# A change to a kernel

A Trainium2 kernel in Tile for eight cores. Each change is traced through the code before it is run; then its result is given, and at the end why.

## The inputs

From the reference program:

~~~python
D_MODEL = 1024
BATCH = 1
SEQ = 2048
DEPTH = 1
GRID_W = 64
CTX_LEN = 256
POOL_WIDTH = 512
POOL_WINDOWS = (2, 4, 8, 16)
POOL_GROUPS = len(POOL_WINDOWS)
POOL_GROUP_DIM = POOL_WIDTH // POOL_GROUPS
MLSTM_HEADS = 4
QK_HEAD_DIM = 64
V_HEAD_DIM = 128
QK_WIDTH = MLSTM_HEADS * QK_HEAD_DIM
MLSTM_WIDTH = MLSTM_HEADS * V_HEAD_DIM
N_GATES = 4 * MLSTM_HEADS
MIX_WIDTH = POOL_WIDTH + MLSTM_WIDTH
IN_WIDTH = POOL_WIDTH + 2 * QK_WIDTH + 2 * MLSTM_WIDTH + N_GATES
CONV_W = 3
CHUNK = 64
D_FF = -(-8 * D_MODEL // (3 * 256)) * 256
EPS = 1e-6
kernel_name = 'hybrid_pool_mlstm_dit_block'
_drawn_inputs = setup_float32
def setup_float32(seed: int = 0) -> dict:
    key = jax.random.key(0)
    ks = jax.random.split(key, 20)
    f32 = jnp.float32
    nrm = lambda k, shape, s: jax.random.normal(k, shape, f32) * s
    gate_i = nrm(ks[7], (DEPTH, 2 * MLSTM_HEADS), 0.1)
    gate_f = 3.0 + 3.0 * jax.random.uniform(ks[8], (DEPTH, 2 * MLSTM_HEADS), f32)
    return {
        'x': nrm(ks[0], (BATCH, SEQ, D_MODEL), 1.0),
        'c': nrm(ks[1], (BATCH, D_MODEL), 1.0),
        'ctx': nrm(ks[2], (BATCH, CTX_LEN, D_MODEL), 1.0),
        'c_ctx': nrm(ks[3], (D_MODEL,), 1.0),
        'w_ada': nrm(ks[4], (DEPTH, D_MODEL, 6 * D_MODEL), D_MODEL ** -0.5),
        'b_ada': nrm(ks[5], (DEPTH, 6 * D_MODEL), 0.02),
        'norm1': 1.0 + nrm(ks[6], (DEPTH, D_MODEL), 0.02),
        'w_in': nrm(ks[9], (DEPTH, D_MODEL, IN_WIDTH), D_MODEL ** -0.5),
        'conv_qk': nrm(ks[10], (DEPTH, CONV_W, 2 * QK_WIDTH), CONV_W ** -0.5),
        'gate_bias': jnp.concatenate([gate_i, gate_f], axis=-1),
        'pool_w': nrm(ks[11], (DEPTH, POOL_GROUPS, POOL_GROUP_DIM, POOL_GROUP_DIM), POOL_GROUP_DIM ** -0.5),
        'pool_scale': 1.0 + nrm(ks[12], (DEPTH, POOL_WIDTH), 0.02),
        'head_norm': 1.0 + nrm(ks[13], (DEPTH, MLSTM_WIDTH), 0.02),
        'w_out': nrm(ks[14], (DEPTH, MIX_WIDTH, D_MODEL), MIX_WIDTH ** -0.5),
        'norm2': 1.0 + nrm(ks[15], (DEPTH, D_MODEL), 0.02),
        'w_up': nrm(ks[16], (DEPTH, D_MODEL, 2 * D_FF), D_MODEL ** -0.5),
        'w_down': nrm(ks[17], (DEPTH, D_FF, D_MODEL), D_FF ** -0.5),
        'norm_f': 1.0 + nrm(ks[18], (D_MODEL,), 0.02),
    }
def setup_float32(seed=0):
    import zlib
    import numpy as np
    out = dict(_drawn_inputs(seed))
    spreads = {}
    factors = {'ctx': 22.919,
     'c_ctx': 11.539,
     'norm1': 5.38,
     'pool_scale': 6.681,
     'head_norm': 64.0,
     'norm2': 14.811,
     'norm_f': 8.294}
    for name, (base, spread) in spreads.items():
        noise = np.random.default_rng([zlib.crc32(name.encode()), seed]).standard_normal(out[name].shape)
        drawn = base * np.exp(spread * noise) if base else spread * noise
        out[name] = __import__('jax').numpy.asarray(drawn.astype(out[name].dtype))
    for name, factor in factors.items():
        out[name] = (out[name] * factor).astype(out[name].dtype)
    return out
def setup_inputs():
    return {k: jnp.asarray(v).astype(jnp.bfloat16) for k, v in setup_float32(0).items()}
~~~

## The kernel

This version passes the check below. Parts that the changes do not touch are left out, as marked.

~~~python
import numpy as np
import ml_dtypes
import concourse.bass as bass
from concourse import mybir
from concourse.libnrt import ArmIdentity, PhysicalAddress, get_dma_mask_from_physical
F32 = mybir.dt.float32
BF = mybir.dt.bfloat16
AF = mybir.ActivationFunctionType
OP = mybir.AluOpType
AX = mybir.AxisListType
GROUPS = [list(range(8))]
EPS = 1e-6
# ... lines 13 to 17 left out
def _const_bf():
# ... lines 19 to 22 left out
    mb = np.where(s >= t, 0.0, 1.0e30)
# ... lines 24 to 68 left out
def kernel(tc, ins, outs):
    nc = tc.nc
    x, c, ctx, c_ctx = ins["x"], ins["c"], ins["ctx"], ins["c_ctx"]
    out = outs[0]
    wada = ins["w_ada"]
    pid = nc.partition_id()
# ... lines 75 to 78 left out
    LN8 = float(np.log(8.0))
    pers = tc.tile_pool(name="pers", bufs=1)
    wk_pool = tc.tile_pool(name="work", bufs=3)
    ps = tc.tile_pool(name="ps", bufs=6, space=bass.MemoryType.PSUM)
    mopool = tc.tile_pool(name="mo", bufs=2, space=bass.MemoryType.PSUM)
    wpool = tc.tile_pool(name="wup", bufs=1)
    with pers as P, wk_pool as W, ps as PS, mopool as MO, wpool as WP, \
            tc.manual_schedule(engines={mybir.EngineType.PE, mybir.EngineType.Activation, mybir.EngineType.DVE,
                                     mybir.EngineType.Pool}):
        def bank(shape=(128, 512), dt=F32):
            return PS.tile(list(shape), dt, tag="bank", name="bank")
        def mobank(shape=(128, 512), dt=F32):
            return MO.tile(list(shape), dt, tag="mo", name="mo")
        def rstd(ss, n, w, bias):
            r = W.tile([128, 8], F32, name="rstd")
            nc.scalar.activation(r[:, 0:w], ss, AF.Ln, scale=1.0 / n, bias=bias)
            nc.scalar.activation(r[:, 0:w], r[:, 0:w], AF.Exp, scale=-0.5)
            return r
        early = tc.tile_pool(name="early", bufs=1)
        with early as E:
# ... lines 99 to 103 left out
            ident, mask_f, mask_b = cbf[:, 0:128], cbf[:, 128:256], cbf[:, 256:384]
            xt = P.tile([128, 2, 1024], BF, name="xt")
            xt_src = x[0, bass.ds(pid * 256, 256), :].rearrange("(t p) d -> p t d", p=128)
            for t in range(2):
# ... lines 108 to 120 stand in the diff
            r0 = 0
            for src, n in rsrc:
                nc.gpsimd.dma_start(rows[r0:r0 + n, :], src.rearrange("(a b) -> a b", b=128))
                r0 += n
            nc.gpsimd.dma_start(rows[72:84, :], ins["conv_qk"][0].rearrange("j (a b) -> (j a) b", b=128))
            tab = P.tile([128, 96], F32, name="tab")
            nc.sync.dma_start(tab[:], tab_d[bass.ds(pid * 128, 128), :])
            win_src = ins["w_in"][0].rearrange("(k p) f -> p k f", p=128)
            def load_cols(tile, c0, n, step):
                for a in range(0, 8, step):
                    nc.sync.dma_start(tile[:, a:a + step], win_src[:, a:a + step, c0:c0 + n])
            wg = E.tile([128, 8, 16], BF, name="wg")
# ... lines 133 to 143 stand in the diff
            nc.sync.dma_start(cf[:], cf_d[:, :])
            id32 = cf[:]
            wv = E.tile([128, 8, 512], BF, name="wv", tag="V")
            load_cols(wv, 1024, 512, 1)
# ... lines 148 to 151 left out
            wa2_src = wada[0, :, bass.ds(pid * 512 + 2048, 512)].rearrange("(k p) f -> p k f", p=128)
# ... lines 153 to 156 left out
            wq = E.tile([128, 8, 256], BF, name="wq", tag="Q")
            load_cols(wq, 512, 256, 2)
# ... lines 159 to 172 left out
            wup = []
# ... lines 174 to 182 left out
            wz = W.tile([128, 512], BF, name="to", bufs=2)
# ... lines 184 to 189 left out
            epst = P.tile([128, 1], F32, name="epst")
# ... lines 191 to 201 left out
            mb = [E.tile([64, 2, 256], F32, name=f"mb{s}") for s in range(2)]
            ends = [E.tile([64, 2], F32, name=f"ends{s}") for s in range(2)]
# ... lines 204 to 208 left out
            vxc = E.tile([128, 2, 129], BF, name="vxc")
# ... lines 210 to 240 left out
            nc.scalar.copy(m1s[:], m1[:].rearrange("p a b -> p (a b)"))
            m1all = E.tile([128, 8, 4], F32, name="m1all")
            with tc.collective(replica_groups=GROUPS, shared_outs=[m1all[:]], sems=1) as cc:
                (rs,) = cc.sems
                inc = cc.remote_dma_broadcast_einops(m1all[:], m1s[:], remote_sem=rs, repeat="R p f -> S p R f")
                cc.wait_inc(rs, inc, acquire=[m1all[:]])
            tr_tile(txs, xn, 1)
            rp = bank((128, 100), BF)
            nc.tensor.transpose(rp[:, 84:100], xh[:], ident[0:16, 0:16])
            nc.tensor.transpose(rp[:, 0:84], rows[:], ident[0:84, 0:84])
            jh = W.tile([16, 128], BF, name="jh", bufs=1)
            sh = E.tile([16, 3], F32, name="sh")
            nc.scalar.activation(jh[:], xh[:], AF.Square, accum_out=sh[:, 2:3])
            par = P.tile([128, 100], F32, name="par")
            nc.vector.tensor_copy(par[:], rp[:])
# ... lines 256 to 262 stand in the diff
            convh = P.tile([128, 12], F32, name="convh")
            nc.vector.tensor_scalar(convh[:], par[:, 72:84], 0.5, None, OP.mult)
            for ty in range(2):
# ... lines 266 to 271 left out
            nc.gpsimd.memset(vxc[:, :, 128:129], 1.0)
            nc.gpsimd.memset(ones_bf[:], 1.0)
            md1 = E.tile([128, 16, 2], F32, name="md1")
            nc.vector.tensor_tensor(md1[:], m1all[:].rearrange("p r (f v) -> p (r f) v", v=2),
                                    badaT[:, 0:16].unsqueeze(2).to_broadcast([128, 16, 2]), OP.add)
            A1 = E.tile([128, 8, 2], F32, name="A1")
            nc.vector.scalar_tensor_tensor(A1[:], md1[:, 8:16, :], 1.0, n1T.unsqueeze(2).to_broadcast([128, 8, 2]), OP.add, OP.mult)
            B1 = md1[:, 0:8, :]
            hx = E.tile([128, 8, 258], BF, name="hx")
            hc = E.tile([128, 8, 256], BF, name="hc")
            def evac_h(txs_, dst, off, v, ks=range(8)):
                for k in ks:
                    src = txs_[k // 4][:, k % 4].rearrange("p a b -> p (a b)")
                    if k >= 4:
                        nc.scalar.activation(dst[:, k, off:off + 256], src, AF.Identity,
                                             scale=A1[:, k, v:v + 1], bias=B1[:, k, v:v + 1])
                    else:
                        nc.vector.tensor_scalar(dst[:, k, off:off + 256], src,
                                                A1[:, k, v:v + 1], B1[:, k, v:v + 1], OP.mult, OP.add)
            evac_h(txs, hx, 1, 0)
            ssc = E.tile([128, 2], F32, name="ssc")
# ... lines 293 to 298 stand in the diff
            nc.vector.tensor_tensor(hh[:], hh[:], A1[:, :, 0:1].to_broadcast([128, 8, 2]), OP.mult)
# ... lines 300 to 307 stand in the diff
                G = mobank((128, 256))
                for i, k in enumerate((0, 4, 1, 5, 2, 6, 3, 7)):
                    nc.tensor.matmul(G[:], wgp[:, k, :], hx[:, k, 1:257] if s == 0 else hc[:, k, :],
# ... lines 311 to 313 left out
            def gate_lf(G):
                F = G[0:64, :]
                sp = W.tile([64, 256], F32, name="sp", bufs=1)
                lf = W.tile([64, 256], F32, name="lf", bufs=1)
                nc.scalar.activation(sp[:], F, AF.Abs)
                nc.scalar.activation(sp[:], sp[:], AF.Exp, scale=-1.0)
                nc.scalar.activation(sp[:], sp[:], AF.Ln, bias=1.0)
                nc.vector.scalar_tensor_tensor(lf[:], F, 0.0, sp[:], OP.min, OP.subtract)
                return lf
            def gate_scan(s, G, lf, between=lambda: None):
                m_ = mb[s]
                for p0 in (0, 32):
                    if p0:
                        between()
                    def od(v):
                        return v if p0 == 0 else v[:, ::-1]
                    nc.vector.tensor_tensor_scan(od(m_[p0:p0 + 4, 1, :]), od(lf[p0:p0 + 4, :]), zr[p0:p0 + 4, :], 0.0, OP.add, OP.add)
                    nc.vector.tensor_tensor_scan(od(m_[p0:p0 + 4, 0, :]), od(lf[p0:p0 + 4, :]), od(G[64 + p0:68 + p0, :]), NEG, OP.add, OP.max)
                u = E.tile([64, 256], F32, name="u0") if s == 0 else W.tile([64, 256], F32, name="Ux", bufs=1)
                nc.vector.tensor_tensor(u[:], G[64:128, :], m_[:, 1, :], OP.subtract)
                for p0 in (0, 32):
                    e = 255 if p0 == 0 else 0
                    nc.vector.tensor_copy(ends[s][p0:p0 + 4, :], m_[p0:p0 + 4, :, e])
                nul = W.tile([64, 1], F32, name="nul")
# ... lines 338 to 344 stand in the diff
                n = len(rows_)
                cps = bank((128, 2 * n, 64))
                for i, src in enumerate(rows_):
                    for tt in range(2):
                        nc.tensor.transpose(cps[:, 2 * i + tt, :], src[:, tt * 128:(tt + 1) * 128], id32)
                cols = E.tile([128, 2 * n, 2, 4], F32, name=name)
                nc.vector.tensor_copy(cols[:], cps[:].rearrange("p s (d e) -> p s d e", d=2)[:, :, :, 0:4])
                return cols[:].rearrange("p s d h -> p s (d h)")
            kT = E.tile([128, 2, 256], BF, name="kT")
            qT = E.tile([128, 2, 256], BF, name="qT")
            kcT = E.tile([128, 256], BF, name="kcT")
            def mm_qk(w, pr):
                pq = bank((128, 258))
                for k in range(8):
                    nc.tensor.matmul(pq[:], w[:, k, pr * 128:pr * 128 + 128], hx[:, k, :], start=(k == 0), stop=(k == 7))
                return pq
            def conv_mid(pq, w1, w, halo):
                t3 = W.tile([128, 256], F32, name="t3", bufs=2)
                nc.scalar.activation(t3[:], pq[:, 1:257] if halo else pq[:, 0:256], AF.Copy, scale=w1)
                return t3
            def conv_rest(t3, pq, w0, w2, halo):
                if halo:
                    nc.vector.scalar_tensor_tensor(t3[:], pq[:, 0:256], w0, t3[:], OP.mult, OP.add)
                    nc.vector.scalar_tensor_tensor(t3[:], pq[:, 2:258], w2, t3[:], OP.mult, OP.add)
                else:
                    nc.vector.scalar_tensor_tensor(t3[:, 1:256], pq[:, 0:255], w0, t3[:, 1:256], OP.mult, OP.add)
                    nc.vector.scalar_tensor_tensor(t3[:, 0:255], pq[:, 1:256], w2, t3[:, 0:255], OP.mult, OP.add)
            def cw(j, blk):
                return convh[:, j * 4 + blk:j * 4 + blk + 1]
            def conv_tanh(t3):
                tn = W.tile([128, 256], F32, name="tn", bufs=2)
                nc.scalar.activation(tn[:], t3[:], AF.Tanh)
                return tn
            def conv_end(dst, t3, tn):
                nc.vector.scalar_tensor_tensor(dst, tn[:], 1.0, t3[:], OP.add, OP.mult)
# ... lines 380 to 385 left out
            kwc = E.tile([128, 128], BF, name="kwc")
            def k_tr():
                kps = []
                for tt in range(2):
                    kp = bank((128, 2, 128), BF)
                    for pr in range(2):
                        nc.tensor.transpose(kp[:, pr, :], kT[:, pr, tt * 128:(tt + 1) * 128], ident)
                    kps.append(kp)
                return kps
            def scaled_k(kps, wc):
                for tt in range(2):
                    for d in range(2):
                        nc.vector.tensor_tensor(
                            kw[:, tt, d, :].rearrange("p (h e) -> p h e", h=4),
                            kps[tt][:].rearrange("p a (b e) -> p (a b) e", b=2),
                            wc[:, tt, d * 4:d * 4 + 4].unsqueeze(2).to_broadcast([128, 4, 64]), OP.mult)
            def state(dst):
                for pr in range(2):
                    st = bank((128, 2, 129))
                    for d in range(2):
                        for hp in range(2):
                            h = pr * 2 + hp
                            for tt in range(2):
                                nc.tensor.matmul(st[hp * 64:(hp + 1) * 64, d, :], kw[:, tt, d, h * 64:(h + 1) * 64],
                                                 vx[:, tt, h, :], start=(tt == 0), stop=(tt == 1))
                    if pr == 0:
                        nc.vector.tensor_copy(dst[:, 0:258], st[:].rearrange("p a b -> p (a b)"))
                    else:
                        nc.scalar.copy(dst[:, 258:516], st[:].rearrange("p a b -> p (a b)"))
            so = E.tile([128, 2, 512], BF, name="so")
            def o_gate(t):
                op_ = bank()
                for k in range(8):
                    nc.tensor.matmul(op_[:], lhs(t, k), wo[:, k, :], start=(k == 0), stop=(k == 7))
                return op_
            def o_tanh(t, op_):
                tn = W.tile([128, 512], BF, name="to", bufs=2)
                nc.scalar.activation(tn[:], op_[:], AF.Tanh, scale=0.5)
                nc.gpsimd.tensor_scalar(so[:, t], tn[:], 0.5, 0.5, OP.mult, OP.add)
# ... lines 425 to 431 stand in the diff
                    nc.vector.tensor_scalar(ct[:, t], ct[:, t], rc[:, t:t + 1], None, OP.mult)
            ux, nulx = gate_scan(0, Gx, lfx, ctx_scale)
            eall = E.tile([64, 8, 2], F32, name="eall")
            with tc.collective(replica_groups=GROUPS, shared_outs=[eall[:]], sems=1, stream="en") as cc:
                (rs,) = cc.sems
                inc = cc.remote_dma_broadcast_einops(eall[:], ends[0][:], remote_sem=rs, repeat="R p f -> S p R f")
                cc.wait_inc(rs, inc, acquire=[eall[:]])
            t3k = [conv_mid(pks[pr], cw(1, 2 + pr), None, True) for pr in range(2)]
            proj_v(0)
# ... lines 441 to 448 stand in the diff
            Gc = gates(1)
            lfc = gate_lf(Gc)
            nc.scalar.preload_act_table_set("exp_and_others")
            tnk = [conv_tanh(t3k[pr]) for pr in range(2)]
            m2 = bank((128, 4))
# ... lines 454 to 459 left out
            m2all = E.tile([128, 8, 4], F32, name="m2all")
            with tc.collective(replica_groups=GROUPS, shared_outs=[m2all[:]], sems=1, stream="m2") as cc:
                (rs,) = cc.sems
                inc = cc.remote_dma_broadcast_einops(m2all[:], m2s[:], remote_sem=rs, repeat="R p f -> S p R f")
# ... lines 464 to 547 stand in the diff
            def gate_diag(o0, hf):
                dg = W.tile([128, 4, 128], BF, name="dg", bufs=2)
                col = md2[:, o0 + hf * 4:o0 + hf * 4 + 4]
                nc.gpsimd.tensor_tensor(dg[:], ident.unsqueeze(1).to_broadcast([128, 4, 128]),
                                        col.unsqueeze(2).to_broadcast([128, 4, 128]), OP.mult)
                return dg
            def gate_row(dst, hf, dg):
                gp = bank()
                nc.tensor.matmul(gp[:], ones_bf[:], dg[:].rearrange("p a b -> p (a b)"), start=True, stop=True)
                nc.scalar.copy(dst[:, hf * 512:(hf + 1) * 512], gp[:])
            dgl = [gate_diag(0, hf) for hf in range(2)]
# ... lines 559 to 564 stand in the diff
            wjs = E.tile([128, 4, 9], F32, name="wjs")
            nc.scalar.copy(wjs[:], wps[:])
            dgs = E.tile([128, 4, 9, 128], BF, name="dgs", tag="A")
            def diag(i, eng):
                eng.tensor_tensor(dgs[:, i], ident.unsqueeze(1).to_broadcast([128, 9, 128]),
# ... lines 570 to 582 stand in the diff
            cst = E.tile([128, 129], BF, name="cst")
            nc.vector.tensor_copy(cst[:], stc[:])
            gcx = E.tile([128, 8, 129], BF, name="gcx")
            with tc.collective(replica_groups=GROUPS, shared_outs=[gcx[:]], sems=1, stream="cx") as cc:
# ... lines 587 to 593 stand in the diff
                rw = bank()
                for s in range(2):
                    nc.tensor.matmul(rw[:, s * 256:(s + 1) * 256], kT[hp * 64:hp * 64 + 64, pr, s * 128:(s + 1) * 128],
                                     qT[hp * 64:hp * 64 + 64, pr, :], start=True, stop=True)
                dl = []
                for d in range(2):
                    dps = bank((128, 384))
                    sel = ident[0:64, d * 32 + h:d * 32 + h + 1].to_broadcast([64, 128])
                    msk = mask_f if d == 0 else mask_b
                    spec = [(0, 0, 256, 0), (256, 128, 256, 256)] if d == 0 else [(0, 0, 128, 0), (128, 0, 256, 256)]
                    for c0, a, b, mc in spec:
                        nc.tensor.matmul(dps[:, c0:c0 + b - a], sel, Mr[:, a:b], start=True, stop=False)
                        nc.tensor.matmul(dps[:, mc:mc + 128], ident, msk, start=False, stop=True)
# ... lines 607 to 632 left out
            def pool_band(gi):
                dp = mobank((128, 256))
                for t in range(2):
                    nc.tensor.matmul(dp[:, t * 128:(t + 1) * 128], pu[:, t, gi * 128:(gi + 1) * 128],
                                     cbf[:, (3 + gi) * 128:(4 + gi) * 128], start=True, stop=True)
                ds_ = W.tile([128, 256], BF, name="ds_", bufs=2)
                nc.vector.tensor_copy(ds_[:], dp[:])
                return ds_
# ... lines 641 to 661 left out
            def att_out(t, h):
                pr = h // 2
                nl = bank((128, 2, 129))
# ... lines 665 to 668 left out
                for d in range(2):
                    for i, (s, c0) in enumerate(parts[d]):
                        nc.tensor.matmul(nl[:, d, :], Pts[:, h, d, c0:c0 + 128], vx[:, s, h, :], start=(i == 0), stop=False)
                    nc.tensor.matmul(nl[:, d, :], qs[:, pr * 2 + d, t * 128:(t + 1) * 128], C0p[:, h, d, :],
                                     start=False, stop=True)
                dv = nl[:, :, 128]
# ... lines 675 to 684 stand in the diff
                    nc.vector.scalar_tensor_tensor(hm[:, t, h], nls[h][:, 0, 0:128], den[:, t, 0, h:h + 1], hb[:], OP.mult, OP.add)
                for h in range(3):
                    j3 = W.tile([128, 128], F32, name="j3", bufs=2)
                    nc.scalar.activation(j3[:], hm[:, t, h], AF.Square, accum_out=ssq[:, t, h:h + 1])
                j3 = W.tile([128, 128], F32, name="j3", bufs=2)
                nc.vector.scalar_tensor_tensor(j3[:], hm[:, t, 3], 1.0, hm[:, t, 3], OP.mult, OP.mult, accum_out=ssq[:, t, 3:4])
                rhs_[t] = rstd(ssq[:, t], 128, 4, epst[:])
            def gate_out(t):
                rh = rhs_[t]
                for h in range(4):
                    nc.vector.scalar_tensor_tensor(hg[:, t, h * 128:(h + 1) * 128], hm[:, t, h], rh[:, h:h + 1],
                                                   so[:, t, h * 128:(h + 1) * 128], OP.mult, OP.mult)
            def mix_heads(t):
                tp = bank((128, 4, 128), BF)
                for h in range(4):
                    nc.tensor.transpose(tp[:, h, :], hg[:, t, h * 128:(h + 1) * 128], ident)
                for h in range(4):
                    nc.vector.tensor_scalar(mixT[:, 4 + h, t * 128:(t + 1) * 128], tp[:, h], hnT[:, h:h + 1], None, OP.mult)
            def out_mm(mo, t, hf, ks):
                for k in ks:
                    nc.tensor.matmul(mo[:], mixT[:, k, t * 128:(t + 1) * 128], wout[:, k, hf * 512:(hf + 1) * 512],
                                     start=False, stop=(k == 7))
            def res_mm(mo, t, hf):
                nc.tensor.matmul(mo[:], ident, xt[:, t, hf * 512:(hf + 1) * 512], start=True, stop=False)
# ... lines 709 to 713 left out
            a1 = att_mm(1)
            combine(0)
            att_p(1, *a1)
# ... lines 717 to 748 stand in the diff
            x2 = L.tile([128, 2, 1024], F32, name="x2")
            x2n = L.tile([128, 2, 1024], BF, name="x2n")
            s2 = L.tile([128, 2, 2], F32, name="s2")
            h2 = L.tile([128, 8, 256], BF, name="h2")
            def rstd2(pair):
                pe = W.tile([128, 1], F32, name="pe")
                nc.vector.tensor_scalar(pe[:], pair[:, 0:1], 1024 * EPS, None, OP.add)
                rr = W.tile([128, 1], F32, name="rr")
                nc.scalar.activation(rr[:], pair[:, 1:2], AF.Ln, bias=pe[:])
                nc.scalar.activation(rr[:], rr[:], AF.Exp, scale=-0.5)
                return rr
            def square(t, hf):
                j4 = W.tile([128, 512], BF, name="junk", bufs=2)
                nc.scalar.activation(j4[:], mos[t, hf][:], AF.Square, accum_out=s2[:, t, hf:hf + 1])
            def norm2(t):
                r2 = rstd2(s2[:, t])
                nc.vector.tensor_scalar(x2n[:, t, 0:512], mos[t, 0][:], r2[:], None, OP.mult)
# ... lines 766 to 784 left out
            j5 = W.tile([128, 512], BF, name="junk", bufs=2)
            nc.vector.tensor_copy(x2[:, 1, 0:512], mos[1, 0][:])
            nc.vector.scalar_tensor_tensor(j5[:], x2[:, 1, 0:512], 1.0, x2[:, 1, 0:512], OP.mult, OP.mult,
                                           accum_out=s2[:, 1, 0:1])
# ... lines 789 to 793 left out
            def up_mm(up, wt, i, c0, c1):
                for ga in range(2):
                    for j, k in enumerate((0, 4, 1, 5, 2, 6, 3, 7)):
                        nc.tensor.matmul(up[:, ga, c0:c1], wt[:, ga, k, i * 128:(i + 1) * 128], h2[:, k, c0:c1],
                                         start=(j == 0), stop=(j == 7))
            def up_act(up, b):
# ... lines 800 to 812 stand in the diff
            dgl = [gate_diag(24, hf) for hf in range(2)]
            nc.gpsimd.tensor_scalar(nf_bc[:], nf_bc[:], 32.0, None, OP.mult)
            for b0, nb, wt in wup:
# ... lines 816 to 822 stand in the diff
            nc.scalar.preload_act_table_set("natural_log_exp_and_others")
            wd = WP.tile([128, 22, 1024], BF, name="wd", offset=0)
# ... lines 825 to 830 left out
            for t in range(2):
                dns = []
                for hf in range(2):
                    dn_ = bank()
# ... lines 835 to 837 left out
                    tmp = L.tile([128, 512], F32, name="tmp", bufs=2)
# ... lines 839 to 841 left out
                    j4 = W.tile([128, 512], BF, name="junk", bufs=2)
# ... lines 843 to 850 left out
                with tc.collective(replica_groups=GROUPS, shared_outs=[og[t][:]], sems=2, stream=f"o{t}") as cc:
                    for arm in tc.SwitchCoreId([mybir.EngineType.Pool, mybir.EngineType.SP], n=128):
# ... lines 853 to 855 left out
                        for hf in range(2):
                            cc.remote_dma(og[t][:, r, hf * 512:hf * 512 + 512], ys[hf][:], remote_sem=cc.sems[hf],
                                          pid=pa.pnc, routing_id=pa.rid,
                                          dma_engine_mask=get_dma_mask_from_physical(arm.pa.phys, dst))
                        if r == 0:
                            tot = sum(get_dma_mask_from_physical(phys_of[arm.logical + q], dst).bit_count() for q in range(8))
                            for hf in range(2):
                                sl = slice(hf * 512, hf * 512 + 512)
                                cc.wait_inc(cc.sems[hf], tot, acquire=[og[t][:, :, sl]])
                                nc.sync.dma_start(ov[t][:, :, sl], og[t][:, :, sl])
~~~

## The check

Each version is built for the chip and then run in the instruction-level simulator with its race detector on. The run must end, and the outputs must be finite and agree with the reference within bounds. A version can fail by a data race, a semaphore race, a deadlock, NaN or inf, wrong values, a read of memory that it has not written, or a refusal by the build. The simulator fills memory that was never written with NaN and refuses most reads of bytes that still belong to an earlier tile. Tile gives a tile its slot at its first write; tiles of one tag take their slots in the order in which the code first writes them, while other ready work may be reordered; a deadlock over slots is found when the kernel is built.

## Change 1, to the kernel above

~~~diff
--- before.py
+++ after.py
@@ -108,13 +108,18 @@
                 nc.sync.dma_start(xt[:, t], xt_src[:, t])
             xh = E.tile([16, 128], BF, name="xh")
             for i, o in enumerate((2047, 256)):
-                nc.scalar.dma_start(xh[i * 8:i * 8 + 8, :],
+                nc.gpsimd.dma_start(xh[i * 8:i * 8 + 8, :],
                                     x[0, bass.ds((pid * 256 + o) % 2048, 1), :].rearrange("o (k f) -> (o k) f", f=128))
             nc.scalar.preload_act_table_set("natural_log_exp_and_others")
             wa1 = E.tile([128, 8, 256], BF, name="wa1", tag="D")
             wa1_src = wada[0, :, bass.ds(pid * 256, 256)].rearrange("(k p) f -> p k f", p=128)
             for a in range(0, 8, 4):
                 nc.sync.dma_start(wa1[:, a:a + 4], wa1_src[:, a:a + 4])
+            ct = E.tile([128, 2, 1024], BF, name="ct", tag="C")
+            ct_src = ctx[0].rearrange("(t p) d -> p t d", p=128)
+            for t in range(2):
+                for hf in range(2):
+                    nc.sync.dma_start(ct[:, t, hf * 512:(hf + 1) * 512], ct_src[:, t, hf * 512:(hf + 1) * 512])
             rows = E.tile([84, 128], BF, name="rows")
             rsrc = [(ins["norm1"][0], 8), (ins["norm2"][0], 8), (ins["b_ada"][0], 48),
                     (ins["head_norm"][0], 4), (ins["pool_scale"][0], 4)]
@@ -133,11 +138,6 @@
             load_cols(wg, 2048, 16, 8)
             gbr = E.tile([1, 16], BF, name="gbr")
             nc.sync.dma_start(gbr[:], ins["gate_bias"][:, :])
-            ct = E.tile([128, 2, 1024], BF, name="ct", tag="C")
-            ct_src = ctx[0].rearrange("(t p) d -> p t d", p=128)
-            for t in range(2):
-                for hf in range(2):
-                    nc.sync.dma_start(ct[:, t, hf * 512:(hf + 1) * 512], ct_src[:, t, hf * 512:(hf + 1) * 512])
             wkk = E.tile([128, 8, 256], BF, name="wkk", tag="K")
             load_cols(wkk, 768, 256, 2)
             cf = P.tile([64, 64], F32, name="cf")
@@ -256,7 +256,6 @@
             nc.vector.tensor_scalar(sh[:, 0:2], tab[0:16, 93:95], sh[:, 2:3], None, OP.mult)
             shp = mobank((128, 2))
             nc.tensor.matmul(shp[:], one16[:], sh[:, 0:2], start=True, stop=True)
-            rh_ = rstd(shp[:], 1024, 2, epst[:])
             warm(4)
             n1T, n2T, badaT = par[:, 0:8], par[:, 8:16], par[:, 16:64]
             hnT, pscT = par[:, 64:68], par[:, 68:72]
@@ -293,6 +292,7 @@
             def ctx_stat(t):
                 j3 = W.tile([128, 1024], BF, name="junk", bufs=2)
                 nc.scalar.activation(j3[:], ct[:, t], AF.Square, accum_out=ssc[:, t:t + 1])
+            rh_ = rstd(shp[:], 1024, 2, epst[:])
             hh = W.tile([128, 8, 2], F32, name="hh")
             nc.vector.tensor_tensor(hh[:], par[:, 84:100].rearrange("p (r k) -> p k r", r=2),
                                     rh_[:, 0:2].unsqueeze(1).to_broadcast([128, 8, 2]), OP.mult)
@@ -300,8 +300,9 @@
             nc.vector.tensor_tensor(hh[:], hh[:], B1[:, :, 0:1].to_broadcast([128, 8, 2]), OP.add)
             nc.vector.tensor_scalar(hx[:, :, 0], hh[:, :, 0], tab[:, 81:82], None, OP.mult)
             nc.vector.tensor_scalar(hx[:, :, 257], hh[:, :, 1], tab[:, 82:83], None, OP.mult)
-            j3 = W.tile([128, 1024], BF, name="junk", bufs=2)
-            nc.vector.scalar_tensor_tensor(j3[:], ct[:, 0], 1.0, ct[:, 0], OP.mult, OP.mult, accum_out=ssc[:, 0:1])
+            for t in range(2):
+                j3 = W.tile([128, 1024], BF, name="junk", bufs=2)
+                nc.vector.scalar_tensor_tensor(j3[:], ct[:, t], 1.0, ct[:, t], OP.mult, OP.mult, accum_out=ssc[:, t:t + 1])
             def lhs(t, k):
                 return hx[:, k, 1 + t * 128:129 + t * 128]
             def gates(s):
@@ -338,7 +339,7 @@
                 nc.vector.tensor_tensor(nul[:], ends[s][:, 1:2], ends[s][:, 0:1], OP.subtract)
                 return u, nul
             def gate_w(s, u, nul):
-                wkr = E.tile([64, 256], F32, name=f"wkr{s}", tag="wkr")
+                wkr = E.tile([64, 256], F32, name=f"wkr{s}")
                 nc.scalar.activation(wkr[:], u[:], AF.Exp, bias=nul[:])
                 return wkr
             def to_cols(name, *rows_):
@@ -425,7 +426,6 @@
             Gx = gates(0)
             lfx = gate_lf(Gx)
             pks = [mm_qk(wkk, pr) for pr in range(2)]
-            nc.scalar.activation(j3[:], ct[:, 1], AF.Square, accum_out=ssc[:, 1:2])
             rc = rstd(ssc[:], 1024, 2, epst[:])
             def ctx_scale():
                 for t in range(2):
@@ -441,8 +441,8 @@
             tcs = tr_banks()
             for t in range(2):
                 tr_tile(tcs, ct, t)
+            evac_h(tcs, hc, 0, 1)
             wkx = gate_w(0, ux, nulx)
-            evac_h(tcs, hc, 0, 1)
             proj_v(1)
             for pr in range(2):
                 conv_rest(t3k[pr], pks[pr], cw(0, 2 + pr), cw(2, 2 + pr), True)
@@ -464,84 +464,12 @@
                 cc.wait_inc(rs, inc, acquire=[m2all[:]])
             op0 = o_gate(0)
             o_tanh(0, op0)
-            prr, ttr = pid // 4, pid % 2
-            pkc = bank((128, 256))
-            for k in range(8):
-                nc.tensor.matmul(pkc[:], wkk[:, k, bass.ds(prr * 128, 128)], hc[:, k, :], start=(k == 0), stop=(k == 7))
-            vcp = bank((128, 256))
-            for k in range(8):
-                nc.tensor.matmul(vcp[:], hc[:, k, bass.ds(ttr * 128, 128)], wv[:, k, bass.ds(prr * 256, 256)],
-                                 start=(k == 0), stop=(k == 7))
-            uc, nulc = gate_scan(1, Gc, lfc)
-            for pr in range(2):
-                conv_end(kT[:, pr], t3k[pr], tnk[pr])
-            wkcr = gate_w(1, uc, nulc)
-            cwc = E.tile([128, 3], F32, name="cwc")
-            cvw = convh[:].rearrange("p (j b) -> p j b", b=4)
-            nc.vector.tensor_scalar(cwc[:], cvw[:, :, 2], tab[:, 83:84], None, OP.mult)
-            nc.vector.scalar_tensor_tensor(cwc[:], cvw[:, :, 3], tab[:, 84:85], cwc[:], OP.mult, OP.add)
-            t3c = conv_mid(pkc, cwc[:, 1:2], None, False)
-            nc.scalar.copy(vxc[:, :, 0:128], vcp[:].rearrange("p (h v) -> p h v", h=2))
-            ab = E.tile([64, 9, 8], F32, name="ab")
-            nc.vector.tensor_tensor(ab[:], tab[0:64, 0:72].rearrange("p (j l) -> p j l", l=8),
-                                    eall[:, :, 1].unsqueeze(1).to_broadcast([64, 9, 8]), OP.mult)
-            ej = E.tile([64, 9], F32, name="ej")
-            nc.vector.tensor_reduce(ej[:], ab[:], AX.X, OP.add)
-            nc.vector.tensor_tensor(ej[:, 0:8], ej[:, 0:8], eall[:, :, 0], OP.add)
-            nc.vector.tensor_tensor(ej[:, 8:9], ej[:, 8:9], ends[1][:, 0:1], OP.add)
-            nc.vector.tensor_tensor(ej[:], ej[:], tab[0:64, 72:81], OP.add)
-            m0 = E.tile([64, 3], F32, name="m0")
-            nc.vector.tensor_reduce(m0[:, 0:1], ej[:], AX.X, OP.max)
-            nc.vector.tensor_scalar(m0[:, 1:2], m0[:, 0:1], -1.0, None, OP.mult)
-            nc.vector.tensor_scalar(m0[:, 2:3], m0[:, 0:1], -LN8, None, OP.add)
-            conv_rest(t3c, pkc, cwc[:, 0:1], cwc[:, 2:3], False)
-            Ux = W.tile([64, 256], F32, name="Ux", bufs=1)
-            nc.vector.tensor_tensor(Ux[:], mb[0][:, 0, :], mb[0][:, 1, :], OP.subtract)
-            Mr = E.tile([64, 256], BF, name="Mr")
-            nc.vector.tensor_scalar(Mr[:], Ux[:], m0[:, 0:1], None, OP.max)
-            flr = E.tile([64, 256], F32, name="flr")
-            nc.vector.scalar_tensor_tensor(flr[:], mb[0][:, 1, :], -1.0, Mr[:], OP.mult, OP.subtract)
-            wj = E.tile([64, 9], BF, name="wj")
-            nc.scalar.activation(wj[:], ej[:], AF.Exp, bias=m0[:, 1:2])
-            wir = E.tile([64, 256], BF, name="wir")
-            nc.scalar.activation(wir[:], Mr[:], AF.Exp, scale=-1.0, bias=m0[:, 2:3])
-            tnc = conv_tanh(t3c)
-            conv_end(kcT[:], t3c, tnc)
-            pqs = [mm_qk(wq, pr) for pr in range(2)]
-            t3q = [conv_mid(pqs[pr], cw(1, pr), None, True) for pr in range(2)]
-            wkc = to_cols("wkc", wkx)
-            kps = k_tr()
-            scaled_k(kps, wkc)
-            op1 = o_gate(1)
-            pay = E.tile([128, 516], BF, name="pay")
-            state(pay)
-            gall = E.tile([128, 8, 516], BF, name="gall", tag="B")
-            with tc.collective(replica_groups=GROUPS, shared_outs=[gall[:]], sems=1, stream="st") as cc:
-                (rs,) = cc.sems
-                inc = cc.remote_dma_broadcast_einops(gall[:], pay[:], remote_sem=rs, repeat="R p f -> S p R f")
-                cc.wait_inc(rs, inc, acquire=[gall[:]])
-            for pr in range(2):
-                conv_rest(t3q[pr], pqs[pr], cw(0, pr), cw(2, pr), True)
-            tnq = [conv_tanh(t3q[pr]) for pr in range(2)]
-            o_tanh(1, op1)
-            nc.scalar.preload_act_table_set("natural_log_exp_and_others")
-            for pr in range(2):
-                conv_end(qT[:, pr], t3q[pr], tnq[pr])
-            wkcc = to_cols("wkcc", wkcr)
-            kcp = bank((128, 128), BF)
-            nc.tensor.transpose(kcp[:], kcT[:, bass.ds(ttr * 128, 128)], ident)
-            wsel = E.tile([128, 8, 2], F32, name="wsel")
-            nc.vector.tensor_tensor(wsel[:], wkcc.rearrange("p s (g e) -> p (s g) e", e=2),
-                                    tab[:, 85:93].unsqueeze(2).to_broadcast([128, 8, 2]), OP.mult)
-            wcs = E.tile([128, 2], F32, name="wcs")
-            nc.vector.tensor_reduce(wcs[:], wsel[:].rearrange("p g e -> p e g"), AX.X, OP.add)
-            nc.vector.tensor_tensor(kwc[:].rearrange("p (h e) -> p h e", h=2), kcp[:].rearrange("p (h e) -> p h e", h=2),
-                                    wcs[:].unsqueeze(2).to_broadcast([128, 2, 64]), OP.mult)
             md2 = P.tile([128, 32], F32, name="md2")
-            nc.vector.tensor_tensor(md2[:], m2all[:].rearrange("p r f -> p (r f)"), badaT[:, 16:48], OP.add)
+            nc.gpsimd.tensor_tensor(md2[:], m2all[:].rearrange("p r f -> p (r f)"), badaT[:, 16:48], OP.add)
             A2 = P.tile([128, 8], F32, name="A2")
-            nc.vector.scalar_tensor_tensor(A2[:], md2[:, 16:24], 1.0, n2T, OP.add, OP.mult)
-            nc.vector.tensor_scalar(A2[:], A2[:], 32.0, None, OP.mult)
+            nc.gpsimd.tensor_scalar(A2[:], md2[:, 16:24], 1.0, None, OP.add)
+            nc.gpsimd.tensor_tensor(A2[:], A2[:], n2T, OP.mult)
+            nc.gpsimd.tensor_scalar(A2[:], A2[:], 32.0, None, OP.mult)
             B2 = md2[:, 8:16]
             g1b = P.tile([128, 1024], F32, name="g1b")
             g2b = P.tile([128, 1024], F32, name="g2b")
@@ -559,6 +487,75 @@
             def fold(ks):
                 for k in ks:
                     nc.gpsimd.tensor_tensor(wout[:, k], wout[:, k], g1b[:], OP.mult)
+            cwc = E.tile([128, 3], F32, name="cwc")
+            cvw = convh[:].rearrange("p (j b) -> p j b", b=4)
+            nc.gpsimd.tensor_scalar(cwc[:], cvw[:, :, 2], tab[:, 83:84], None, OP.mult)
+            c3 = E.tile([128, 3], F32, name="c3")
+            nc.gpsimd.tensor_scalar(c3[:], cvw[:, :, 3], tab[:, 84:85], None, OP.mult)
+            nc.gpsimd.tensor_tensor(cwc[:], cwc[:], c3[:], OP.add)
+            Ux = W.tile([64, 256], F32, name="Ux", bufs=1)
+            nc.gpsimd.tensor_tensor(Ux[:], mb[0][:, 0, :], mb[0][:, 1, :], OP.subtract)
+            prr, ttr = pid // 4, pid % 2
+            pkc = bank((128, 256))
+            for k in range(8):
+                nc.tensor.matmul(pkc[:], wkk[:, k, bass.ds(prr * 128, 128)], hc[:, k, :], start=(k == 0), stop=(k == 7))
+            vcp = bank((128, 256))
+            for k in range(8):
+                nc.tensor.matmul(vcp[:], hc[:, k, bass.ds(ttr * 128, 128)], wv[:, k, bass.ds(prr * 256, 256)],
+                                 start=(k == 0), stop=(k == 7))
+            uc, nulc = gate_scan(1, Gc, lfc)
+            pqs = [mm_qk(wq, pr) for pr in range(2)]
+            wkc = to_cols("wkc", wkx)
+            for pr in range(2):
+                conv_end(kT[:, pr], t3k[pr], tnk[pr])
+            kps = k_tr()
+            ab = E.tile([64, 9, 8], F32, name="ab")
+            nc.vector.tensor_tensor(ab[:], tab[0:64, 0:72].rearrange("p (j l) -> p j l", l=8),
+                                    eall[:, :, 1].unsqueeze(1).to_broadcast([64, 9, 8]), OP.mult)
+            ej = E.tile([64, 9], F32, name="ej")
+            nc.vector.tensor_reduce(ej[:], ab[:], AX.X, OP.add)
+            nc.vector.tensor_tensor(ej[:, 0:8], ej[:, 0:8], eall[:, :, 0], OP.add)
+            nc.vector.tensor_tensor(ej[:, 8:9], ej[:, 8:9], ends[1][:, 0:1], OP.add)
+            nc.vector.tensor_tensor(ej[:], ej[:], tab[0:64, 72:81], OP.add)
+            m0 = E.tile([64, 3], F32, name="m0")
+            nc.vector.tensor_reduce(m0[:, 0:1], ej[:], AX.X, OP.max)
+            nc.vector.tensor_scalar(m0[:, 1:2], m0[:, 0:1], -1.0, None, OP.mult)
+            nc.vector.tensor_scalar(m0[:, 2:3], m0[:, 0:1], -LN8, None, OP.add)
+            wj = E.tile([64, 9], BF, name="wj")
+            nc.scalar.activation(wj[:], ej[:], AF.Exp, bias=m0[:, 1:2])
+            t3c = conv_mid(pkc, cwc[:, 1:2], None, False)
+            nc.scalar.copy(vxc[:, :, 0:128], vcp[:].rearrange("p (h v) -> p h v", h=2))
+            wkcr = gate_w(1, uc, nulc)
+            Mr = E.tile([64, 256], BF, name="Mr")
+            nc.vector.tensor_scalar(Mr[:], Ux[:], m0[:, 0:1], None, OP.max)
+            wir = E.tile([64, 256], BF, name="wir")
+            nc.scalar.activation(wir[:], Mr[:], AF.Exp, scale=-1.0, bias=m0[:, 2:3])
+            t3q = [conv_mid(pqs[pr], cw(1, pr), None, True) for pr in range(2)]
+            for hf in range(2):
+                gate_row(g1b, hf, dgl[hf])
+            fold(range(1))
+            conv_rest(t3c, pkc, cwc[:, 0:1], cwc[:, 2:3], False)
+            tnc = conv_tanh(t3c)
+            for pr in range(2):
+                conv_rest(t3q[pr], pqs[pr], cw(0, pr), cw(2, pr), True)
+            tnq = [conv_tanh(t3q[pr]) for pr in range(2)]
+            op1 = o_gate(1)
+            conv_end(kcT[:], t3c, tnc)
+            wkcc = to_cols("wkcc", wkcr)
+            kcp = bank((128, 128), BF)
+            nc.tensor.transpose(kcp[:], kcT[:, bass.ds(ttr * 128, 128)], ident)
+            for pr in range(2):
+                conv_end(qT[:, pr], t3q[pr], tnq[pr])
+            scaled_k(kps, wkc)
+            o_tanh(1, op1)
+            nc.scalar.preload_act_table_set("natural_log_exp_and_others")
+            flr = E.tile([64, 256], F32, name="flr")
+            nc.vector.scalar_tensor_tensor(flr[:], mb[0][:, 1, :], -1.0, Mr[:], OP.mult, OP.subtract)
+            uf = to_cols("uf", ux, flr)
+            u8 = E.tile([128, 2, 8], F32, name="u8")
+            nc.vector.tensor_scalar(u8[:], uf[:, 0:2], -LN8, None, OP.add)
+            flo = E.tile([128, 2, 8], F32, name="flo")
+            nc.scalar.activation(flo[:], uf[:, 2:4], AF.Exp)
             wps = bank((128, 4, 9))
             for i in range(4):
                 nc.tensor.matmul(wps[:, i, :], selq[:, i, :], wj[:], start=True, stop=True)
@@ -570,13 +567,20 @@
                                   wjs[:, i].unsqueeze(2).to_broadcast([128, 9, 128]), OP.mult)
             for i in range(2):
                 diag(i, nc.gpsimd)
-            uf = to_cols("uf", ux, flr)
-            u8 = E.tile([128, 2, 8], F32, name="u8")
-            nc.vector.tensor_scalar(u8[:], uf[:, 0:2], -LN8, None, OP.add)
-            flo = E.tile([128, 2, 8], F32, name="flo")
-            nc.scalar.activation(flo[:], uf[:, 2:4], AF.Exp)
-            for hf in range(2):
-                gate_row(g1b, hf, dgl[hf])
+            pay = E.tile([128, 516], BF, name="pay")
+            state(pay)
+            gall = E.tile([128, 8, 516], BF, name="gall", tag="B")
+            with tc.collective(replica_groups=GROUPS, shared_outs=[gall[:]], sems=1, stream="st") as cc:
+                (rs,) = cc.sems
+                inc = cc.remote_dma_broadcast_einops(gall[:], pay[:], remote_sem=rs, repeat="R p f -> S p R f")
+                cc.wait_inc(rs, inc, acquire=[gall[:]])
+            wsel = E.tile([128, 8, 2], F32, name="wsel")
+            nc.vector.tensor_tensor(wsel[:], wkcc.rearrange("p s (g e) -> p (s g) e", e=2),
+                                    tab[:, 85:93].unsqueeze(2).to_broadcast([128, 8, 2]), OP.mult)
+            wcs = E.tile([128, 2], F32, name="wcs")
+            nc.vector.tensor_reduce(wcs[:], wsel[:].rearrange("p g e -> p e g"), AX.X, OP.add)
+            nc.vector.tensor_tensor(kwc[:].rearrange("p (h e) -> p h e", h=2), kcp[:].rearrange("p (h e) -> p h e", h=2),
+                                    wcs[:].unsqueeze(2).to_broadcast([128, 2, 64]), OP.mult)
             stc = bank((128, 129))
             for hp in range(2):
                 nc.tensor.matmul(stc[hp * 64:hp * 64 + 64, :], kwc[:, hp * 64:hp * 64 + 64], vxc[:, hp, :], start=True, stop=True)
@@ -587,7 +591,7 @@
                 (rs,) = cc.sems
                 inc = cc.remote_dma_broadcast_einops(gcx[:], cst[:], remote_sem=rs, repeat="R p f -> S p R f")
                 cc.wait_inc(rs, inc, acquire=[gcx[:]])
-            fold(range(5))
+            fold(range(1, 5))
             Pts = E.tile([128, 4, 2, 384], BF, name="Pts", tag="V")
             def att_mm(h):
                 pr, hp = h // 2, h % 2
@@ -675,10 +679,11 @@
                 nc.scalar.activation(den[:, t, :, h], dv, AF.Abs)
                 return nl
             rhs_ = {}
-            def normalise(t, nls):
+            def normalise(t, nls, between=lambda: None):
                 dt_ = den[:, t].rearrange("p d h -> p (d h)")
                 nc.vector.tensor_tensor(dt_, dt_, flo[:, t], OP.max)
                 nc.vector.reciprocal(dt_, dt_)
+                between()
                 for h in range(4):
                     hb = W.tile([128, 128], F32, name="hb", bufs=4)
                     nc.scalar.activation(hb[:], nls[h][:, 1, 0:128], AF.Copy, scale=den[:, t, 1, h:h + 1])
@@ -717,32 +722,34 @@
             pool_in(1)
             a2 = att_mm(2)
             fold(range(5, 8))
+            dss = [pool_band(gi) for gi in range(2)]
             att_p(2, *a2)
-            dss = [pool_band(gi) for gi in range(2)]
             combine(1)
             a3 = att_mm(3)
             for gi in range(2):
                 pool_out(gi, dss[gi])
+            dss += [pool_band(gi) for gi in range(2, 4)]
             att_p(3, *a3)
-            dss += [pool_band(gi) for gi in range(2, 4)]
-            nl0 = [att_out(0, h) for h in range(4)]
             for gi in range(2, 4):
                 pool_out(gi, dss[gi])
+            mos = {}
+            def mix_pool(t, hf):
+                mos[t, hf] = bank() if t else mobank()
+                res_mm(mos[t, hf], t, hf)
+                out_mm(mos[t, hf], t, hf, range(4))
+            nl0 = [att_out(0, h) for h in range(4)]
             normalise(0, nl0)
+            mix_pool(0, 0)
             nl1 = [att_out(1, h) for h in range(4)]
-            normalise(1, nl1)
-            gate_out(0)
+            normalise(1, nl1, lambda: gate_out(0))
+            mix_pool(0, 1)
+            mix_heads(0)
             gate_out(1)
-            mos = {}
-            for t in range(2):
-                for hf in range(2):
-                    mos[t, hf] = bank() if t else mobank()
-                    res_mm(mos[t, hf], t, hf)
-                    out_mm(mos[t, hf], t, hf, range(4))
-            for t in range(2):
-                mix_heads(t)
+            mix_pool(1, 0)
             for hf in range(2):
                 out_mm(mos[0, hf], 0, hf, range(4, 8))
+            mix_heads(1)
+            mix_pool(1, 1)
         with tc.tile_pool(name="late", bufs=1, reuse_waits="tile") as L, tc.tile_pool(name="wup2", bufs=1, reuse_waits="tile") as WQ:
             for i in range(3, 6):
                 load_up(WQ, *up_chunks[i], (i - 3) * 16384)
@@ -800,13 +807,14 @@
                 sg = W.tile([128, 256], BF, name="sg")
                 nc.scalar.activation(sg[:], up[:, 0, :], AF.Silu)
                 nc.vector.tensor_tensor(act[:, b, :], up[:, 1, :], sg[:], OP.mult)
-            ups = [bank((128, 2, 256)) for _ in range(2)] + [mobank((128, 2, 256))]
+            ups = [bank((128, 2, 256)) for _ in range(2)] + [mobank((128, 2, 256)) for _ in range(2)]
             for i in range(2):
                 up_mm(ups[i], wup[0][2], i, 0, 128)
             h2_tr(1)
-            up_mm(ups[2], wup[0][2], 2, 0, 128)
+            for i in range(2, 4):
+                up_mm(ups[i], wup[0][2], i, 0, 128)
             nc.scalar.preload_act_table_set("silu_and_others")
-            for i in range(3):
+            for i in range(4):
                 up_mm(ups[i], wup[0][2], i, 128, 256)
                 up_act(ups[i], i)
             keep(1)
@@ -816,7 +824,7 @@
                 if b0 == 4:
                     for hf in range(2):
                         gate_row(g2b, hf, dgl[hf])
-                for i in range(3 if b0 == 0 else 0, nb):
+                for i in range(nb if b0 else 0):
                     up = bank((128, 2, 256))
                     up_mm(up, wt, i, 0, 256)
                     up_act(up, b0 + i)
~~~

### Trace

1. The hunks, in the diff's order.
 - `xh` loads move from `nc.scalar` to `nc.gpsimd` DMA (tile `xh`, 16 rows).
 - The `ct` load (tag "C") is issued before `rows` instead of after `gbr`.
 - `rh_ = rstd(shp...)` moves below `ctx_stat`; it reads mo tile `shp` and writes an `rstd` slot.
 - Both halves of `ssc` are now computed on DVE; the ACT square of `ct[:, 1]` goes.
 - `wkr` loses its shared tag: two E slots of 1 KiB.
 - `evac_h(tcs, hc, 0, 1)` precedes `gate_w(0, ...)`.
 - The large block after `o_tanh(0, op0)` is removed and rebuilt in another order; `md2`, `A2`, `cwc` and `Ux` go to Pool, and `c3` is new.
 - `gate_row(g1b)`, `fold(range(1))`, `uf`/`u8`/`flo`, `state(pay)` and the "st" collective change places.
 - `fold(range(5))` becomes `fold(range(1, 5))`.
 - `normalise` takes a `between` callback; the pool, mix and head calls are reordered.
 - The up projection takes four early blocks instead of three, two of them in mo banks.

2. `xh` and `ct`. Each `xh` DMA writes 8 rows of BF from `x`, without a cast, which the Trainium skill allows on the GpSimd queue. The readers are the transpose into `rp[:, 84:100]` and the Square into `sh`, both later in the text, and Tile tracks them. `ct` is written in four DMAs before any reader in either order. Both close.

3. `rh_` and `ssc`. `rh_` is first read by `nc.vector.tensor_tensor(hh[:], ...)`, which follows the moved line. Does `shp` now stay live across another mo allocation? The mo tag has two slots. Between the two places of `rstd` come `warm(4)`, `evac_h` and left-out lines; the next printed mo allocation is `G` in `gates`, after `rh_`. Whether the left-out lines take a mo slot is not visible. For `ssc`, the DVE loop writes `ssc[:, 0:1]` and `ssc[:, 1:2]` before `rc = rstd(ssc[:], 1024, 2, epst[:])`, so both columns have a writer. `ct` is scaled in place later by `ctx_scale`, on the same engine and after the squares. That closes.

4. `wkr`. Untagged, `wkr0` and `wkr1` have a slot each, so `wkcr` need not wait for the transposes in `to_cols("wkc", wkx)`. The growth is 256 × 4 = 1 KiB per partition. The E pool total cannot be formed from the printed lines.

5. Pool operands in the rebuilt block. `md2` reads `m2all` (E) and `badaT` (a slice of `par`, in P); `A2` reads `md2` and `n2T`; `cwc` and `c3` read `convh` and `tab`; `Ux` reads `mb[0]`. All lie in SBUF, so the rule that GpSimd cannot touch PSUM is kept. Arithmetic: (`md2`+1)·`n2T`·32, and `c3` plus the first product, are the old sums in separate instructions. `m2all` is acquired by its `cc.wait_inc` before `md2`. `md2[:, 0:8]` is read by `gate_diag(0, hf)`, later on Pool. These close on values and legality.

6. The slot of `Ux`. Two allocations carry that name in pool W:
 - in `gate_scan`: `u = E.tile([64, 256], F32, name="u0") if s == 0 else W.tile([64, 256], F32, name="Ux", bufs=1)`;
 - in the block: `Ux = W.tile([64, 256], F32, name="Ux", bufs=1)`.
 Neither gives a tag, so the tag follows the name, and `bufs=1` leaves one slot. The question is which is first written first, and whether the first can be released before the second is needed.

7. The old order. `uc, nulc = gate_scan(1, Gc, lfc)` wrote `u` first. Its last read was `wkcr = gate_w(1, uc, nulc)` on ACT. Later DVE wrote `Ux` by `nc.vector.tensor_tensor(Ux[:], mb[0]..., OP.subtract)`, and that waited for the ACT read. No line on the way to that read needed `Ux`. One slot sufficed.

8. The new order. The first write of the block's `Ux` is `nc.gpsimd.tensor_tensor(Ux[:], mb[0][:, 0, :], mb[0][:, 1, :], OP.subtract)`, which now stands before `uc, nulc = gate_scan(1, Gc, lfc)`. The call's first write to its own `u` is `nc.vector.tensor_tensor(u[:], G[64:128, :], m_[:, 1, :], OP.subtract)`. Tiles of one tag get first writes in code order, so `Ux` takes the slot and `u` must wait until `Ux` is released.

9. What releases `Ux`? Its only reader is `nc.vector.tensor_scalar(Mr[:], Ux[:], m0[:, 0:1], None, OP.max)`. It is on DVE and stands far below `gate_scan(1)`: after the `conv_end` pair, `ab`, `ej` and `m0`. DVE is listed in `tc.manual_schedule(engines={...})`, so its order is the written one, and the Trainium skill's PSUM page states that the VectorE queue is strict FIFO. DVE would stop at the write of `u`, and the `Mr` instruction that frees the slot is behind it on the same queue.

10. Could the order of DVE be relaxed to let `Mr` through? Even then `Mr` reads `m0[:, 0:1]`, the maximum of `ej`. `ej[:, 8:9]` adds `ends[1][:, 0:1]`, and `ends[1]` is written by `nc.vector.tensor_copy(ends[s][p0:p0 + 4, :], ...)` inside `gate_scan(1)`, after the write of `u` in the text. That copy needs only `m_`, so data alone does not bar it, but the written DVE order does. The cycle is thus: write of `u` waits for release of `Ux`; release waits for `Mr`; `Mr` follows the write of `u` on DVE. It involves no timing.

11. Could the first writes be swapped, `u` before `Ux`, as the engines differ? Tile's rule for one tag is code order, and Pool is in the manual set as well, so the Pool write is placed where it is written. Nothing in the printed code gives either tile another tag or a second buffer. The question follows through to a failure.

12. The remaining places, briefly. At `pkc` and after, PSUM tag "bank" (six slots) holds `pkc`, `vcp`, `pqs` ×2, the temporary `cps` and `kps` ×2. `cps` is copied out by DVE before `kps`, so six are live once `kps` exists: `pkc`, `vcp`, 2 `pqs`, 2 `kps`. `gate_row` takes a bank after `vcp` has been copied by ACT, which closes. At `op1`, `pkc` and `pqs` have had their last reads in `conv_rest`.

13. `gate_row(g1b)` precedes `fold(range(1))`, and `fold(range(1, 5))` with `fold(range(5, 8))` cover the remaining k once each. `flr` reads `Mr` after it is written. In the tail, `mix_pool(0, 0)` and `mix_pool(0, 1)` take the two mo slots, and the `pool_band` tiles in mo have earlier readers. `up_mm` covers blocks 0 to 3 early, and `range(nb if b0 else 0)` skips all of block group 0, consistent if its `nb` is 4, as the test `b0 == 4` suggests. No second fault shows here.

14. Weighing. The step 8 to 11 cycle holds on every schedule and shows when slots are assigned at build time, before values or races could be observed. The unseen E total is a lesser risk at 1 KiB of growth. The forecast is a deadlock over the single "Ux" slot, found by the build.

Verdict before the run: it deadlocks (chance of passing: 4 in 100).

### Result

The version deadlocked.

~~~text
concourse.bass_interp.DeadlockException: Deadlock detected!
Tile Ux_665 (needed by I-666, InstTensorTensor from kernel.py::334) is waiting for a slot of tag 'Ux' (without tag= or offset=, a tile's tag is its name) of pool 'work' (bufs=1); all of that tag's slots are held by Ux_641.
Tile wd_1869 (needed by I-1870, InstDMACopy from kernel.py::835) is waiting for a slot of tag 'offset=0 bytes=45056 bufs=1 align_bytes=32' of pool 'wup' (bufs=1); live tiles on the bytes of that tag's free slots: wup0_226, wup4_243, wup8_260.
If the tiles on a line above must be live at the same time, raise bufs= for their tag or give some of them another tag.
If tiles on the same bytes must be live at the same time, give one of them other bytes, for example with offset= or a larger ring window.
Core 0, ins I-667, InstTensorCopy from kernel.py::337 deadlocked waiting for instruction I-666, InstTensorTensor from kernel.py::334 to start in instruction I-667
Core 0, ins I-668, InstTensorCopy from kernel.py::337 deadlocked waiting for instruction I-667, InstTensorCopy from kernel.py::337 to start in instruction I-668
Core 0, ins I-670, InstTensorTensor from kernel.py::339 deadlocked waiting for instruction I-667, InstTensorCopy from kernel.py::337 to complete in instruction I-670
Core 0, ins I-670, InstTensorTensor from kernel.py::339 deadlocked waiting for instruction I-668, InstTensorCopy from kernel.py::337 to complete in instruction I-670
Core 0, ins I-693, InstTensorCopy from kernel.py::352 deadlocked waiting for instruction I-670, InstTensorTensor from kernel.py::339 to start in instruction I-693
Core 0, ins I-694, InstTensorScalarPtr from kernel.py::380 deadlocked waiting for instruction I-693, InstTensorCopy from kernel.py::352 to start in instruction I-694
Core 0, ins I-695, InstTensorScalarPtr from kernel.py::380 deadlocked waiting for instruction I-694, InstTensorScalarPtr from kernel.py::380 to start in instruction I-695
[cut]
~~~

## Trying a fix

Steps 8 to 10 found it: `Ux_641` is Pool's tile, and `Ux_665` is `u` at line 334, needed by I-666. The Pool write must follow `wkcr`. The same slip recurs in `t3`: `t3q[1]` needs `t3c`'s slot before `tnc`, so `conv_end(kcT[:], t3c, tnc)` must precede `t3q`.

~~~diff
--- before.py
+++ after.py
@@ -494,6 +494,4 @@
             nc.gpsimd.tensor_scalar(c3[:], cvw[:, :, 3], tab[:, 84:85], None, OP.mult)
             nc.gpsimd.tensor_tensor(cwc[:], cwc[:], c3[:], OP.add)
-            Ux = W.tile([64, 256], F32, name="Ux", bufs=1)
-            nc.gpsimd.tensor_tensor(Ux[:], mb[0][:, 0, :], mb[0][:, 1, :], OP.subtract)
             prr, ttr = pid // 4, pid % 2
             pkc = bank((128, 256))
@@ -527,9 +525,10 @@
             nc.scalar.copy(vxc[:, :, 0:128], vcp[:].rearrange("p (h v) -> p h v", h=2))
             wkcr = gate_w(1, uc, nulc)
+            Ux = W.tile([64, 256], F32, name="Ux", bufs=1)
+            nc.gpsimd.tensor_tensor(Ux[:], mb[0][:, 0, :], mb[0][:, 1, :], OP.subtract)
             Mr = E.tile([64, 256], BF, name="Mr")
             nc.vector.tensor_scalar(Mr[:], Ux[:], m0[:, 0:1], None, OP.max)
             wir = E.tile([64, 256], BF, name="wir")
             nc.scalar.activation(wir[:], Mr[:], AF.Exp, scale=-1.0, bias=m0[:, 2:3])
-            t3q = [conv_mid(pqs[pr], cw(1, pr), None, True) for pr in range(2)]
             for hf in range(2):
                 gate_row(g1b, hf, dgl[hf])
@@ -537,9 +536,10 @@
             conv_rest(t3c, pkc, cwc[:, 0:1], cwc[:, 2:3], False)
             tnc = conv_tanh(t3c)
+            conv_end(kcT[:], t3c, tnc)
+            t3q = [conv_mid(pqs[pr], cw(1, pr), None, True) for pr in range(2)]
             for pr in range(2):
                 conv_rest(t3q[pr], pqs[pr], cw(0, pr), cw(2, pr), True)
             tnq = [conv_tanh(t3q[pr]) for pr in range(2)]
             op1 = o_gate(1)
-            conv_end(kcT[:], t3c, tnc)
             wkcc = to_cols("wkcc", wkcr)
             kcp = bank((128, 128), BF)
~~~

`Ux` now waits only for the ACT read in `wkcr`, which needs no later Pool or DVE work. `t3q[0]` takes `t3k[1]`'s slot and `t3q[1]` takes `t3c`'s, freed ahead of both `conv_rest` calls. No space is added. The `pqs` banks live longer, but `op1` still fits as the sixth, and `wkcc` takes `pkc`'s. The remaining risk is the reordered tail, where left-out lines release the mo slots needed by the fourth early up block. Chance of passing: 77 in 100.

The patched version passed the check.

The run confirms that both moves together end without deadlock; neither was tested alone, and the patched version was not run on a chip. The patch cures the fault for the check. It gives up `Ux` being computed ahead of `gate_scan(1, Gc, lfc)` and `t3q` ahead of `gate_row`. "The Pool write must follow `wkcr`" and "must precede `t3q`" are too strong: where space allows, another slot for each would do.

## Why change 1 failed

The rule, from the code and the message: a tile with neither `tag=` nor `offset=` shares the slots of its name in its pool. When a first write finds all of them held, the release that it waits for must not depend, directly or through other instructions, on anything that stands behind that write on an engine kept in order. Before the change `gate_w(1, uc, nulc)` could read `u` with no need of `Ux`. For `t3`, likewise, `conv_end(kcT[:], t3c, tnc)` came before both `t3q` writes, so two slots were enough.

On a chip. The build stops while the instructions are being ordered, so no program exists and nothing reaches a chip.

The trace in hindsight. Steps 6 to 9 decided it. Step 12's bank count stands. In detail, before `op1`, `gate_row` needs banks while `pkc`, two `pqs` and two `kps` are live, five of six, which leaves one bank for its two calls in turn; they fit because the copy out of `gp` frees each. Step 11's doubt, whether `u` could be first, is settled by the message. Steps 3 and 4 rest on left-out lines. Step 13's "No second fault shows here" is false: `conv_mid` allocates under tag `t3` with `bufs=2`, and the new order writes `t3c` and both `t3q` tiles before `tnc = conv_tanh(t3c)`. The write of the second `t3q` on ACT would wait for a slot held by `t3c` or the first `t3q`, and the ACT reads that must precede either release stand behind it in ACT's written order. The failing run did not reach this, because ACT is held earlier, at `wj`, which needs `ej`. No run shows that fault by itself: the patched version mends both places at once.

To carry over. When a tile's first write is moved ahead of a call or of another tile's reads, list the tiles that share its tag, those that a callee allocates under a default tag included, and count its slots. Where a first write finds none free, check that the release it waits for needs nothing that stands behind that write on an engine kept in written order, neither the slot's last read itself nor an instruction on which that read depends.
